# A change to a kernel

A Trainium2 kernel in raw Bass. Each change is traced through the code before it is run; then its result is given, and at the end why.

## The inputs

From the reference program:

~~~python
D_MODEL = 1024
BATCH = 1
SEQ = 256
DEPTH = 2
HEAD_DIM = 64
N_BRANCH = 4
ROPE_THETA = 500000.0
PARTIAL_ROT = HEAD_DIM // 4
Q_BLOCK = 128
NORM_EPS = 1e-6
DSA_HEADS = 4
IDX_HEADS = 8
IDX_DIM = 32
IDX_ROT = IDX_DIM // 4
DSA_TOPK_MAX = 256
SB_HEADS = 4
MOBA_HEADS = 4
MOBA_BLOCK = 256
MOBA_TOPK = 3
MOBA_Q_BLOCK = 64
MLA_HEADS = 4
MLA_Q_RANK = 256
MLA_KV_RANK = 128
MLA_NOPE = 64
MLA_ROPE = 32
MLA_V = 64
BRANCH_WIDTH = 4 * HEAD_DIM
D_FF = 4 * D_MODEL
IN_WIDTHS = (
    DSA_HEADS * HEAD_DIM, DSA_HEADS * HEAD_DIM, DSA_HEADS * HEAD_DIM,
    IDX_HEADS * IDX_DIM, IDX_DIM, IDX_HEADS,
    SB_HEADS * HEAD_DIM, SB_HEADS * HEAD_DIM, SB_HEADS * HEAD_DIM,
    MOBA_HEADS * HEAD_DIM, MOBA_HEADS * HEAD_DIM, MOBA_HEADS * HEAD_DIM,
    MLA_Q_RANK, MLA_KV_RANK, MLA_ROPE,
    N_BRANCH * D_MODEL,
)
N_IN = sum(IN_WIDTHS)
kernel_name = 'hybrid_gated_sparse_sb_moba_mla'
_drawn_inputs = setup_inputs
def setup_inputs(seed: int = 0) -> dict:
    key = jax.random.key(seed)
    ks = jax.random.split(key, 14)
    f32 = jnp.float32
    def nrm(k, shape, scale):
        return jax.random.normal(k, shape, f32) * scale
    return {
        'x': nrm(ks[0], (BATCH, SEQ, D_MODEL), 1.0),
        'norm_mix': 1.0 + nrm(ks[1], (DEPTH, D_MODEL), 0.05),
        'w_in': nrm(ks[2], (DEPTH, D_MODEL, N_IN), D_MODEL ** -0.5),
        'b_gate': nrm(ks[3], (DEPTH, N_BRANCH, D_MODEL), 0.1),
        'mla_q_norm': 1.0 + nrm(ks[4], (DEPTH, MLA_Q_RANK), 0.05),
        'mla_kv_norm': 1.0 + nrm(ks[5], (DEPTH, MLA_KV_RANK), 0.05),
        'w_uq': nrm(ks[6], (DEPTH, MLA_Q_RANK, MLA_HEADS * (MLA_NOPE + MLA_ROPE)), MLA_Q_RANK ** -0.5),
        'w_ukv': nrm(ks[7], (DEPTH, MLA_KV_RANK, MLA_HEADS * (MLA_NOPE + MLA_V)), MLA_KV_RANK ** -0.5),
        'w_branch': nrm(ks[8], (DEPTH, N_BRANCH, BRANCH_WIDTH, D_MODEL), BRANCH_WIDTH ** -0.5),
        'w_out': nrm(ks[9], (DEPTH, D_MODEL, D_MODEL), D_MODEL ** -0.5),
        'norm_mlp': 1.0 + nrm(ks[10], (DEPTH, D_MODEL), 0.05),
        'w_up': nrm(ks[11], (DEPTH, D_MODEL, D_FF), D_MODEL ** -0.5),
        'w_down': nrm(ks[12], (DEPTH, D_FF, D_MODEL), D_FF ** -0.5),
        'norm_final': 1.0 + nrm(ks[13], (D_MODEL,), 0.05),
    }
def setup_inputs(seed=0):
    import zlib
    import numpy as np
    out = dict(_drawn_inputs(seed))
    spreads = {}
    factors = {'mla_q_norm': 8.0, 'mla_kv_norm': 4.388}
    for name, (base, spread) in spreads.items():
        noise = np.random.default_rng([zlib.crc32(name.encode()), seed]).standard_normal(out[name].shape)
        drawn = base * np.exp(spread * noise) if base else spread * noise
        out[name] = jnp.asarray(drawn.astype(out[name].dtype))
    for name, factor in factors.items():
        out[name] = (out[name] * factor).astype(out[name].dtype)
    return out
~~~

## The kernel

This version passes the check below. Parts that the changes do not touch are left out, as marked.

~~~python
from contextlib import ExitStack
import concourse.bass as bass
from concourse import mybir
DEPTH, SEQ, D_MODEL, D_FF = 2, 256, 1024, 4096
P = 128
TT = SEQ // P
KT = D_MODEL // P
HEAD_DIM, N_BRANCH, HEADS = 64, 4, 4
IDX_HEADS, IDX_DIM, IDX_TOP = 8, 32, SEQ // 4
MLA_Q, MLA_KV, MLA_NOPE, MLA_ROPE = 256, 128, 64, 32
MLA_QK = MLA_NOPE + MLA_ROPE
NORM_EPS, ROPE_THETA = 1e-6, 500000.0
BW = HEADS * HEAD_DIM
GATE0 = 3016
GROUPS = [((1024, 296), (2856, 160)), ((2344, 512),), ((1320, 512),), ((512, 512),), ((1832, 512),), ((0, 512),)]
GROUP_W = [sum(w for _, w in parts) for parts in GROUPS]
IK, IW, SQ, CKV, KR, CQ, SK, IQ, MQ, MK, DQ, DK, ZW = 0, 32, 40, 296, 424, 456, 712, 968, 1224, 1480, 1736, 1992, 2248
QUARTERS = 4
CHUNKS = [("group", 0, quarter) for quarter in range(QUARTERS)]
CHUNKS += [("group", g, half) for g in range(1, 5) for half in range(2)] + [("uq",), ("ukv",)]
CHUNKS += [("group", 5, 0), ("group", 5, 1)]
CHUNKS += [("gate", j) for j in range(16)]
PROJ_ORDER = [1, 2, 3, 0]
# ... lines 24 to 26 left out
NCH = len(CHUNKS)
CW = 2048
C_GATE, C_BRANCH, C_OUT, C_MLP = 16, 32, 36, 40
RING = 3
FF_STEPS = D_FF // 256
def parts_of(g):
    return QUARTERS if g == 0 else 2
def chunk_width(c):
    kind = CHUNKS[c]
    if kind[0] == "group":
        return GROUP_W[kind[1]] * KT // parts_of(kind[1])
    return {"uq": 2 * HEADS * MLA_QK, "ukv": HEADS * 2 * MLA_NOPE}.get(kind[0], CW)
SMALL_AT = [0]
for _c in range(C_GATE):
    SMALL_AT.append(SMALL_AT[-1] + P * chunk_width(_c))
CONSTS = dict(ident=128, negsuf=128, negones=128, causal=128, past=128, rope=TT * 56, num=3)
CONST_AT, CONST_W = {}, 0
# ... lines 44 to 46 left out
NEG, TAKEN = -1.0e30, -3.0e38
GAIN_MIX, GAIN_MLP, GAIN_Q, GAIN_KV, GAIN_W = 0, 1024, 2048, 2304, 2432
def psum_plan():
    jobs, fills = {}, [0] * 8
    def add(job, bank):
        jobs[job] = (bank, fills[bank])
        fills[bank] += 1
    stream = [("hT", q) for q in range(4)]
    for g in range(5):
        stream += [("group", g, 0), ("group", g, 1)]
    stream += [("uq", 0), ("uq", 1), ("ukv", 0), ("ukv", 1), ("group", 5, 0), ("group", 5, 1)]
    stream += [("gate", j) for j in range(16)]
    stream += [("proj", n, q) for n in range(N_BRANCH) for q in range(4)]
    stream += [("out", half, tt) for half in range(2) for tt in range(TT)]
    stream += [("h2T", q) for q in range(4)]
    for n, job in enumerate(stream):
        add(job, n % 4)
    for j in range(FF_STEPS):
        add(("up", j), j % 3)
    for tt in range(TT):
        for half in range(2):
            add(("down", tt, half), 4 + 2 * tt + half)
    for n, name in enumerate(["sq", "ik", "ckv", "sk", "cq", "iq"]):
        add(("T", name), 4 + n % 4)
    for qt in (1, 0):
# ... lines 72 to 78 left out
            add(("PT", s), 6)
        if s % 2:
            add(("O", s // 2), 7)
    return jobs, fills
JOBS, FILLS = psum_plan()
def used_plan():
    plan, count = [], 0
    for kind in CHUNKS:
        fills = {"group": ("group", *kind[1:2], 1), "uq": ("uq", 1), "ukv": ("ukv", 1), "gate": kind,
                 "branch": ("proj", kind[-1], 3), "out": ("out", *kind[1:2], 1), "up": kind}.get(kind[0])
        if fills is None or (kind[0] in ("group", "out") and kind[2] < (parts_of(kind[1]) if kind[0] == "group" else 2) - 1):
            count += kind != ("down", FF_STEPS - 1)
            plan.append([None, count, None])
        else:
            b, turn = JOBS[fills]
            plan.append([b, turn + 1, FILLS[b]])
    return [(b, n, count if b is None else per) for b, n, per in plan], count
USED_BY, CHUNKS_USED = used_plan()
SQUARES, NORMED = 12, 12
NORMS, ROPES, POOL_LINKS, ACT_LINKS = 8, 6, 6 + 2 * 4 + 4, 8
def build(nc, x, w_small, w_big, gains, gate_bias, consts, out):
    F32, F32R, BF16 = mybir.dt.float32, mybir.dt.float32r, mybir.dt.bfloat16
    ALU, ACT, AX = mybir.AluOpType, mybir.ActivationFunctionType, mybir.AxisListType
    ctx = ExitStack()
    with ctx:
        def sb(name, shape, dt=F32, where=ctx):
            return where.enter_context(nc.sbuf_tensor(name, shape, dt))
        def sem(name):
            return ctx.enter_context(nc.semaphore(name))
# ... lines 108 to 117 left out
        aT_hi = sb("aT_hi", [P, KT, SEQ], F32R)
        aT_lo = sb("aT_lo", [P, KT, SEQ], F32R)
# ... lines 120 to 141 left out
        def piece(n, blocks=2):
            return qk_region[:, 512 * n:512 * n + 256 * blocks].rearrange("p (b t) -> p b t", t=SEQ)
# ... lines 144 to 160 left out
            xn = sb("xn", [P, TT, D_MODEL], where=third)
            act_sq = sb("act_sq", [P, 3, 512], where=third)
            uT_hi = sb("uT_hi", [P, 3, 512], F32R, where=third)
            uT_lo = sb("uT_lo", [P, 3, 512], F32R, where=third)
        bank = [ctx.enter_context(nc.psum_tensor(f"bank{n}", [P, 512], F32)) for n in range(8)]
        def const(name, a=0, b=None):
            at = CONST_AT[name]
            return cst[:, at + a:at + (CONSTS[name] if b is None else b)]
        ident, negsuf, negones, causal = (const(n) for n in ("ident", "negsuf", "negones", "causal"))
# ... lines 170 to 181 left out
        normed_ready = sem("normed_ready")
# ... lines 183 to 190 left out
        negmax_ready = sem("negmax_ready")
        probs_ready = sem("probs_ready")
        cum_done = sem("cum_done")
        first_of_pair = sem("first_of_pair")
        o_hi_ready = sem("o_hi_ready")
        gates_ready = sem("gates_ready")
        pool_sums = sem("pool_sums")
        merged_ready = sem("merged_ready")
        relu_ready = sem("relu_ready")
        u_hi_ready, u_lo_ready = sem("u_hi_ready"), sem("u_lo_ready")
        const_ready = sem("const_ready")
        stored = sem("stored")
        ONE = 1
        def wait_filled(e, l, job, more=0):
            b, turn = JOBS[job]
            e.wait_ge(filled[b], l * FILLS[b] + ONE + turn + 1 + more)
        def wait_drained(e, l, job, more=0):
            b, turn = JOBS[job]
            e.wait_ge(drained[b], l * FILLS[b] + ONE + turn + 1 + more)
        def wait_empty(e, l, job, more=0):
            b, turn = JOBS[job]
            e.wait_ge(drained[b], l * FILLS[b] + ONE + turn + more)
        def wait_read(e, l, jobs, empty=None):
            need = {}
            for job in jobs:
                b, turn = JOBS[job]
                need[b] = max(need.get(b, 0), turn + 1)
            if empty is not None:
                b, turn = JOBS[empty]
                need[b] = max(need.get(b, 0), turn)
            for b, turn in need.items():
                e.wait_ge(drained[b], l * FILLS[b] + ONE + turn)
        def wait_chunk_used(e, l, c, more=0):
            if CHUNKS[c][0] == "down" and CHUNKS[c][1] == FF_STEPS - 1:
                wait_filled(e, l, ("down", 1, 1))
                return
            signal, count, per_layer = USED_BY[c % NCH]
            e.wait_ge(chunk_used if signal is None else filled[signal],
                      l * per_layer + ONE + count - (per_layer if c < 0 else 0) + more)
        def wait_head_done(e, l, s):
            if s % 2:
                wait_filled(e, l, ("O", s // 2))
            else:
                e.wait_ge(first_of_pair, l * 8 + s // 2 + 1)
        def bank_of(job):
            return bank[JOBS[job][0]]
        def filled_of(job):
            return filled[JOBS[job][0]]
        def drained_of(job):
            return drained[JOBS[job][0]]
        def four(b):
            return b[:, :].rearrange("p (a t) -> p a t", t=P)
        def a_tiles(aT, q):
            return aT[:, 4 * (q % 2):4 * (q % 2) + 4, P * (q // 2):P * (q // 2) + P]
        def two(ap):
            return ap.rearrange("p (a t) -> p a t", t=SEQ)
        SB_KIND, MOBA_KIND, MLA_KIND, DSA_KIND = range(4)
        def head_scale(s):
            return float(MLA_QK) ** -0.5 if s // 4 == MLA_KIND else 1.0
        def group_pieces(g, tt, b):
            if g == 0:
                rep = b[:, 8:IDX_DIM].unsqueeze(1).to_broadcast([P, 4, IDX_DIM - 8])
                return [(ik_rep[:, tt, :, 8:IDX_DIM], rep), (zq[:, tt, IK:IK + GROUP_W[0]], b[:, 0:GROUP_W[0]])]
            if g in (4, 5):
                at = MQ if g == 4 else DQ
                return [(zq[:, tt, at:at + 512], b[:, :])]
            v, at, first = {1: (1, CQ, True), 2: (0, SK, False), 3: (2, IQ, True)}[g]
            a, c = (0, 256) if first else (256, 0)
            return [(values[:, tt, v, :], b[:, a:a + 256]), (zq[:, tt, at:at + 256], b[:, c:c + 256])]
        def evac_uq(e, l, tt):
            job = ("uq", tt)
            wait_filled(e, l, job)
            if tt == 0:
                e.activation(q_cat[:, tt, :], bank_of(job)[:, 0:384], ACT.Copy).then_inc(drained_of(job), 1)
            else:
                e.tensor_copy(q_cat[:, tt, :], bank_of(job)[:, 0:384]).then_inc(drained_of(job), 1)
        def evac_ukv(e, l, tt):
            job = ("ukv", tt)
# ... lines 269 to 272 left out
            if tt == 0:
                e.activation(k_to, kv[:, :, 0:MLA_NOPE], ACT.Copy)
                e.activation(v_to, kv[:, :, MLA_NOPE:128], ACT.Copy).then_inc(drained_of(job), 1)
            else:
                e.tensor_copy(k_to, kv[:, :, 0:MLA_NOPE])
                e.tensor_copy(v_to, kv[:, :, MLA_NOPE:128]).then_inc(drained_of(job), 1)
        block = ctx.enter_context(nc.Block())
        @block.sync
        def _(sp):
            def load(l, c):
                sp.wait_ge(lo_ready, l * NCH + c + 1)
                if c < C_GATE:
                    n = chunk_width(c)
                    src = w_small[l, SMALL_AT[c]:SMALL_AT[c + 1]].rearrange("(p n) -> p n", n=n)
                    sp.dma_start(stage[:, c % RING, 0:n], src).then_inc(loaded[c % RING], 16)
                else:
                    sp.dma_start(stage[:, c % RING, :], w_big[l, c - C_GATE, :, :]).then_inc(loaded[c % RING], 16)
            def load_mix_gain(l):
                sp.dma_start(gain[:, 0:GAIN_MLP], gains[l, 0:GAIN_MLP].partition_broadcast(P)).then_inc(mix_loaded, 16)
            def load_gains(l):
                sp.dma_start(gain[:, GAIN_MLP:], gains[l, GAIN_MLP:].partition_broadcast(P)).then_inc(gains_loaded, 16)
                sp.dma_start(bias[:, :], gate_bias[l, :, :]).then_inc(gains_loaded, 16)
            with sp.Fori(0, DEPTH) as l:
                load(l, 0)
                sp.wait_ge(x_loaded[1], 16)
                for c in range(1, 4):
                    load(l, c)
                sp.wait_ge(normed_ready, l * NORMED + 2)
                load_gains(l)
                for c in range(4, C_MLP + 3):
                    load(l, c)
                with sp.Fori(0, 4) as i:
                    for c in range(C_MLP + 3, C_MLP + 9):
                        sp.wait_ge(lo_ready, l * NCH + i * 6 + c + 1)
                        sp.dma_start(stage[:, c % RING, :], w_big[l, i * 6 + (c - C_GATE), :, :])\
                          .then_inc(loaded[c % RING], 16)
                for c in range(C_MLP + 27, NCH):
                    load(l, c)
                sp.wait_ge(normed_ready, l * NORMED + 4)
                load_mix_gain(l + 1)
            sp.wait_ge(normed_ready, DEPTH * NORMED + 2 * TT)
            sp.dma_start(out.rearrange("b (t p) d -> p (b t) d", p=P), xn[:, :, :]).then_inc(stored, 16)
            sp.wait_ge(stored, 16)
        @block.gpsimd
        def _(pool):
            pool.wait_ge(consts_loaded, 16)
            one = const("num", 2, 3).to_broadcast([P, P])
            pool.tensor_tensor(ident_bf[:, :], ident, one, ALU.mult)
            pool.tensor_tensor(causal_bf[:, :], causal, one, ALU.mult)
            pool.tensor_tensor(past_bf[:, :], const("past"), one, ALU.mult).then_inc(const_ready, 1)
            def norm_factor(l, n):
                halves = n in (0, 1, 6, 7)
# ... lines 325 to 337 left out
            NORM_LINK = {0: 0, 1: 2, 2: 6, 3: 7, 4: 8, 5: 9, 6: 14, 7: 16}
            ROPE_LINK = {"ik": 4, "kr": 5, "iq": 10, "m": 11, "mlaq": 12, "d": 13}
            def rope(l, name, src, heads, half, tab, dst=None, copies=1):
# ... lines 341 to 348 left out
                pool.tensor_tensor(tmp[2], x2, cos, ALU.mult)
                pool.tensor_tensor(tmp[3], x1, sin, ALU.mult).then_inc(pool_link, 1)
                pool.wait_ge(pool_link, l * POOL_LINKS + ROPE_LINK[name] + 1)
                if copies > 1:
# ... lines 353 to 356 left out
            def group_there(l, g):
                for tt in range(TT):
                    wait_drained(pool, l, (*g, tt))
            def heads_of(a, n, dim):
                return zq[:, :, a:a + n * dim].rearrange("p t (h d) -> p t h d", d=dim)
            with pool.Fori(0, DEPTH) as l:
# ... lines 363 to 381 left out
                for k in range(8):
                    wait_drained(pool, l, ("proj", 1 + k // 4, k % 4))
                    if k >= 4:
                        pool.wait_ge(pool_sums, l * 8 + k - 3)
# ... lines 386 to 392 left out
        def _(act):
            def split_hi(l, c, i=None):
                n, more = (chunk_width(c), 0) if i is None else (CW, i * (1 if CHUNKS[c - RING][0] == "up" else 3))
                act.wait_ge(loaded[c % RING], (l * (NCH // RING) + c // RING + 1 + (0 if i is None else i * 2)) * 16)
                wait_chunk_used(act, l, c - RING, more)
                act.activation(w_hi[:, c % RING, 0:n], stage[:, c % RING, 0:n], ACT.Copy).then_inc(hi_ready, 1)
            def x_squares(l, n, after):
                for half in range(2):
                    wait_drained(act, l, after(n % 2, half))
                    cols = slice(512 * half, 512 * half + 512)
                    act.activation(junk[n % 2][:, cols], x_sb[:, n % 2, cols], ACT.Square, scale=D_MODEL ** -0.5,
                                   accum_out=sumsq[:, n, half:half + 1]).then_inc(squares_ready, 1)
            def c_squares(l, n, tt, at, width):
                wait_drained(act, l, ("group", 0 if at == CKV else 1, tt))
                act.activation(small_junk[n - 2][:, 0:width], zq[:, tt, at:at + width], ACT.Square,
                               scale=float(width) ** -0.5, accum_out=sumsq[:, n, 0:1]).then_inc(squares_ready, 1)
            def a_hi(l, name, q):
                job = (name, q)
                wait_filled(act, l, job)
                act.activation(a_tiles(aT_hi, q), four(bank_of(job)), ACT.Copy).then_inc(a_hi_ready, 1)
            def evac_group(l, g):
                job = ("group", g, 0)
                wait_filled(act, l, job)
                b = bank_of(job)
                for k, (dst, src) in enumerate(group_pieces(g, 0, b)):
                    last = act.activation(dst, src, ACT.Copy)
                last.then_inc(drained_of(job), 1)
            def evac_t(l, name, dst, rows=P, scale=1.0):
                job = ("T", name)
                wait_filled(act, l, job)
                act.activation(dst, two(bank_of(job)[0:rows, :]), ACT.Copy, scale=scale).then_inc(drained_of(job), 1)
            def c_hi(l, name, a, n):
                job = ("T", name)
                wait_filled(act, l, job)
                act.activation(cT_hi[:, a:a + n, :], two(bank_of(job)[:, 0:256 * n]), ACT.Copy).then_inc(c_hi_ready, 1)
            def index_relu(l, qt):
                for r in range(4):
                    job = ("idx", qt, r)
                    n = 4 * (1 - qt) + r
                    wait_filled(act, l, job)
                    if n >= 2:
                        act.wait_ge(rel_used, l * 8 + n - 1)
                    w = 256 * (1 + qt)
                    act.activation(rel[:, n % 2, 0:w], bank_of(job)[:, 0:w], ACT.Relu,
                                   scale=float(IDX_DIM) ** -0.5).then_inc(drained_of(job), 1)
            def head_finish(l, s):
                if s >= 2:
                    wait_head_done(act, l, s - 2)
                if s // 4 == SB_KIND:
                    act.wait_ge(cum_done, l * 4 + s + 1)
                    act.activation(probsT[:, s % 2, :], bank_of(("S", s))[:, 0:384], ACT.Exp)\
                       .then_inc(drained_of(("S", s)), 1)
                else:
                    wait_filled(act, l, ("PT", s))
                    act.activation(probsT[:, s % 2, :], bank_of(("PT", s))[:, 0:384], ACT.Copy)\
                       .then_inc(drained_of(("PT", s)), 1)
            def head_start(l, s):
                S, pr = bank_of(("S", s)), probs[:, s % 2, :]
# ... lines 451 to 457 left out
                else:
                    act.wait_ge(negmax_ready, l * 12 + s - 3)
                    for qt, (a, b) in enumerate(((0, 128), (128, 384))):
                        last = act.activation(pr[:, a:b], S[:, a:b], ACT.Exp, bias=negmax[:, s % 2, qt:qt + 1],
                                              scale=head_scale(s), accum_out=rowsum[:, s % 2, qt:qt + 1])
                    last.then_inc(drained_of(("S", s)), 1)
            def gate_logits(l, j):
                job = ("gate", j)
                wait_filled(act, l, job)
                for f in range(2):
                    last = act.activation(gates[:, j, 256 * f:256 * f + 256], bank_of(job)[:, 256 * f:256 * f + 256],
                                          ACT.Identity, bias=bias[:, 2 * j + f:2 * j + f + 1])
                last.then_inc(drained_of(job), 1)
            def sigmoid(l, n):
                b = PROJ_ORDER[n]
                wait_drained(act, l, ("gate", 15))
                act.activation(gates[:, 4 * b:4 * b + 4, :], gates[:, 4 * b:4 * b + 4, :], ACT.Sigmoid)\
                   .then_inc(gates_ready, 1)
            def o_hi(l, p):
                wait_head_done(act, l, 2 * p + 1)
                act.activation(oT_hi[:, p, :], bank_of(("O", p))[:, 0:256], ACT.Copy).then_inc(o_hi_ready, 1)
            act.preload_act_table_set("sigmoid_and_others")
            for tt in range(TT):
                act.dma_start(x_sb[:, tt, :], x[0, P * tt:P * tt + P, :]).then_inc(x_loaded[tt], 16)
            act.dma_start(cst[:, :], consts).then_inc(consts_loaded, 16)
            act.dma_start(gain[:, 0:GAIN_MLP], gains[0, 0:GAIN_MLP].partition_broadcast(P)).then_inc(mix_loaded, 16)
            with act.Fori(0, DEPTH) as l:
                split_hi(l, 0)
# ... lines 486 to 546 left out
                    act.wait_ge(merged_ready, l * 4 + q + 1)
                    act.activation(aT_hi[:, 2 * q:2 * q + 2, :], merged[:, 2 * q:2 * q + 2, :], ACT.Copy)\
                       .then_inc(a_hi_ready, 1)
                for k in range(3):
                    split_hi(l, C_OUT + k + 2)
                for tt in range(TT):
                    x_squares(l, 6 + tt, lambda tt, half: ("out", half, tt))
                    if tt == 0:
                        split_hi(l, C_MLP + 1)
                    for q in (2 * tt, 2 * tt + 1):
                        a_hi(l, "h2T", q)
                split_hi(l, C_MLP + 2)
                def mlp(k, i=None):
                    more = 0 if i is None else i
                    job = ("up", k)
                    wait_filled(act, l, job, more)
                    act.activation(act_sq[:, k % 3, :], bank_of(job)[:, :], ACT.Relu).then_inc(relu_ready, 1)
                    if C_MLP + 3 + 2 * k < NCH:
                        split_hi(l, C_MLP + 3 + 2 * k, i)
                    wait_drained(act, l, job, more)
                    act.activation(uT_hi[:, k % 3, :], act_sq[:, k % 3, :], ACT.Copy).then_inc(u_hi_ready, 1)
                    if C_MLP + 4 + 2 * k < NCH:
                        split_hi(l, C_MLP + 4 + 2 * k, i)
                mlp(0)
                with act.Fori(0, 4) as i:
                    for k in (1, 2, 3):
                        mlp(k, i)
                for k in (13, 14, 15):
                    mlp(k)
            for tt in range(TT):
                x_squares(DEPTH, tt, lambda tt, half: ("down", tt, half))
        @block.vector
        def _(dve):
            links = [0]
            def link(ins):
                links[0] += 1
                ins.then_inc(dve_link, 1)
                dve.wait_ge(dve_link, links[0])
# ... lines 585 to 587 left out
            for b in range(4, 8):
                dve.memset(bank[b][:, :], 0.0).then_inc(filled[b], 1)
            def split_lo(l, c, i=None):
                n, more = (chunk_width(c), 0) if i is None else (CW, i * 6)
                dve.wait_ge(hi_ready, l * NCH + c + 1 + more)
                dve.tensor_tensor(w_lo[:, c % RING, 0:n], stage[:, c % RING, 0:n],
                                  w_hi[:, c % RING, 0:n].bitcast(F32), ALU.subtract).then_inc(lo_ready, 1)
            def residual(l, tt, half, job):
                wait_filled(dve, l, job)
                dve.wait_ge(x_loaded[tt], 16)
                xs = x_sb[:, tt, 512 * half:512 * half + 512]
                dve.tensor_tensor(xs, bank_of(job)[:, :], xs, ALU.add).then_inc(drained_of(job), 1)
            def x_norm(l, n, gain_at):
                dve.wait_ge(rstd_ready, l * NORMS + n + 1)
                if gain_at == GAIN_MIX:
                    dve.wait_ge(mix_loaded, l * 16 + 16)
                for half in range(2):
                    cols = slice(512 * half, 512 * half + 512)
                    dve.scalar_tensor_tensor(xn[:, n % 2, cols], x_sb[:, n % 2, cols], rstd[:, n:n + 1],
                                             gain[:, gain_at + 512 * half:gain_at + 512 * half + 512],
                                             ALU.mult, ALU.mult).then_inc(normed_ready, 1)
            def add_and_norm(l, name, jobs, first, gain_at, n, chunks=()):
                early = name == "h2T"
                for tt, half in ((0, 0), (1, 0), (0, 1)) if early else ((0, 0), (0, 1)):
                    residual(l, tt, half, jobs(tt, half))
                x_norm(l, first, gain_at)
                if not early:
                    residual(l, 1, 0, jobs(1, 0))
                if name is not None:
                    for q in range(2):
                        a_lo(l, name, q, n)
                residual(l, 1, 1, jobs(1, 1))
                for c in chunks[:-1]:
                    split_lo(l, c)
                x_norm(l, first + 1, gain_at)
                for c in chunks[-1:] if not early else ():
                    split_lo(l, c)
                if name is not None:
                    for q in (2, 3):
                        a_lo(l, name, q, n)
                if early:
                    split_lo(l, chunks[0])
            def c_norm_of(l, n, tt, at, to, width, gain_at):
                dve.wait_ge(rstd_ready, l * NORMS + n + 1)
                dve.scalar_tensor_tensor(c_norm[:, tt, to:to + width], zq[:, tt, at:at + width], rstd[:, n:n + 1],
                                         gain[:, gain_at:gain_at + width], ALU.mult, ALU.mult)\
                   .then_inc(normed_ready, 1)
            def a_lo(l, name, q, n):
                job = (name, q)
                dve.wait_ge(a_hi_ready, l * 12 + n + q + 1)
                dve.tensor_tensor(a_tiles(aT_lo, q), four(bank_of(job)), a_tiles(aT_hi, q).bitcast(F32),
                                  ALU.subtract).then_inc(drained_of(job), 1)
            def evac_group(l, g):
                job = ("group", g, 1)
                wait_filled(dve, l, job)
                for dst, src in group_pieces(g, 1, bank_of(job)):
                    last = dve.tensor_copy(dst, src)
                last.then_inc(drained_of(job), 1)
            def evac_t(l, name, dst, rows=P, w=512):
                job = ("T", name)
                wait_filled(dve, l, job)
                src = bank_of(job)[0:rows, 0:w]
                dve.tensor_copy(dst, two(src) if w == 512 else src).then_inc(drained_of(job), 1)
            def c_lo(l, name, a, n):
                job = ("T", name)
                dve.wait_ge(c_hi_ready, l * 2 + (1 if name == "ckv" else 2))
                dve.tensor_tensor(cT_lo[:, a:a + n, :], two(bank_of(job)[:, 0:256 * n]),
                                  cT_hi[:, a:a + n, :].bitcast(F32), ALU.subtract).then_inc(drained_of(job), 1)
            SPAN = {0: (0, 128), 1: (128, 384)}
            def index_scores(l, qt):
# ... lines 658 to 671 left out
            def top_round(n):
                for qt in (1, 0):
                    link(dve.max(top8[:, qt, :], score[n % 2][:, slice(*SPAN[qt])]))
                    link(dve.match_replace(score[1 - n % 2][:, slice(*SPAN[qt])], top8[:, qt, :],
                                           score[n % 2][:, slice(*SPAN[qt])], TAKEN))
            def index_mask():
                link(dve.tensor_scalar(score[1][:, :], score[0][:, :], TAKEN, NEG, ALU.not_equal, ALU.mult))
                dve.tensor_copy(dsa_mask[:, 128:256], score[1][:, 128:256])
                dve.tensor_tensor(dsa_mask[:, 0:128], score[1][:, 0:128], causal, ALU.add)
                dve.tensor_tensor(dsa_mask[:, 256:384], score[1][:, 256:384], causal, ALU.add).then_inc(mask_ready, 1)
            def head_max(l, s):
                S = bank_of(("S", s))
                wait_filled(dve, l, ("S", s))
                dve.reduce_max(rowmax[:, s % 2, 0:1], S[:, 0:128], AX.X)
                link(dve.reduce_max(rowmax[:, s % 2, 1:2], S[:, 128:384], AX.X))
                dve.tensor_scalar(negmax[:, s % 2, :], rowmax[:, s % 2, :], -head_scale(s), None, ALU.mult)\
                   .then_inc(negmax_ready, 1)
            def head_norm(l, s):
                wait_drained(dve, l, ("S", s))
                link(dve.reciprocal(rowinv[:, s % 2, :], rowsum[:, s % 2, :]))
                for qt in range(2):
                    a, b = SPAN[qt]
                    last = dve.tensor_scalar(probs[:, s % 2, a:b], probs[:, s % 2, a:b],
                                             rowinv[:, s % 2, qt:qt + 1], None, ALU.mult)
                last.then_inc(probs_ready, 1)
            def softplus(l, s):
                dve.wait_ge(ln_ready, l * 4 + s + 1)
                dve.scalar_tensor_tensor(probs[:, s % 2, :], bank_of(("S", s))[:, 0:384], 0.0, probs[:, s % 2, :],
                                         ALU.max, ALU.add).then_inc(probs_ready, 1)
            def o_lo(l, p):
                dve.wait_ge(o_hi_ready, l * 8 + p + 1)
                dve.tensor_tensor(oT_lo[:, p, :], bank_of(("O", p))[:, 0:256], oT_hi[:, p, :].bitcast(F32),
                                  ALU.subtract).then_inc(drained_of(("O", p)), 1)
# ... lines 705 to 720 left out
            def merged_lo(l, q):
                dve.wait_ge(a_hi_ready, l * 12 + 4 + q + 1)
                dve.tensor_tensor(aT_lo[:, 2 * q:2 * q + 2, :], merged[:, 2 * q:2 * q + 2, :],
                                  aT_hi[:, 2 * q:2 * q + 2, :].bitcast(F32), ALU.subtract)\
                   .then_inc(merged_lo_ready, 1)
            with dve.Fori(0, DEPTH) as l:
# ... lines 727 to 787 left out
                        merge(l, n, q)
                        if n == N_BRANCH - 1 and q >= 1:
                            merged_lo(l, q - 1)
                        if q == 3 and n == 0 or q == 0 and 1 <= n < N_BRANCH - 1:
                            split_lo(l, C_BRANCH + n + 2)
                merged_lo(l, 3)
                split_lo(l, C_BRANCH + 5)
                for k in range(3):
                    split_lo(l, C_OUT + k + 2)
                add_and_norm(l, "h2T", lambda tt, half: ("out", half, tt), 6, GAIN_MLP, 8, (C_MLP + 1,))
                split_lo(l, C_MLP + 2)
                def mlp(k, i=None):
                    more = 0 if i is None else i
                    job = ("up", k)
                    dve.wait_ge(relu_ready, l * FF_STEPS + k + 1 + 3 * more)
                    dve.scalar_tensor_tensor(act_sq[:, k % 3, :], bank_of(job)[:, :], 0.0, act_sq[:, k % 3, :],
                                             ALU.max, ALU.mult).then_inc(drained_of(job), 1)
                    if C_MLP + 3 + 2 * k < NCH:
                        split_lo(l, C_MLP + 3 + 2 * k, i)
                    dve.wait_ge(u_hi_ready, l * FF_STEPS + k + 1 + 3 * more)
                    dve.tensor_tensor(uT_lo[:, k % 3, :], act_sq[:, k % 3, :], uT_hi[:, k % 3, :].bitcast(F32),
                                      ALU.subtract).then_inc(u_lo_ready, 1)
                    if C_MLP + 4 + 2 * k < NCH:
                        split_lo(l, C_MLP + 4 + 2 * k, i)
                mlp(0)
                with dve.Fori(0, 4) as i:
                    for k in (1, 2, 3):
                        mlp(k, i)
                for k in (13, 14, 15):
                    mlp(k)
            add_and_norm(DEPTH, None, lambda tt, half: ("down", tt, half), 0, GAIN_MIX, 0)
        @block.tensor
        def _(pe):
            pe.wait_ge(const_ready, 1)
            def products(dst, a_hi, a_lo, b_hi, b_lo, start, stop):
                pe.matmul(dst, a_hi, b_lo, start=start, stop=False)
                pe.matmul(dst, a_hi, b_hi, start=False, stop=False)
                return pe.matmul(dst, a_lo, b_hi, start=False, stop=stop)
            def wait_chunk(l, c, i=None):
                pe.wait_ge(lo_ready, l * NCH + RING + c + 1 + (0 if i is None else i * 6))
            def weights(c, width):
                n = chunk_width(c)
                return [w[:, c % RING, 0:n].rearrange("p (k f) -> p k f", f=width) for w in (w_hi, w_lo)]
            def x_transposes(l, name, n, tt, later=0):
                for q in (2 * tt, 2 * tt + 1):
                    job = (name, q)
                    pe.wait_ge(normed_ready, l * NORMED + NORMED * later + n + q + 1)
                    wait_empty(pe, l, job, FILLS[JOBS[job][0]] * later)
                    for k in range(4):
                        at = P * (4 * (q % 2) + k)
                        last = pe.transpose(bank_of(job)[:, P * k:P * k + P], xn[:, tt, at:at + P], ident)
                    last.then_inc(filled_of(job), 1)
            def group_part(l, c, tt):
                _, g, part = CHUNKS[c]
# ... lines 842 to 854 left out
                if part == parts_of(g) - 1:
                    last.then_inc(filled_of(job), 1)
                elif tt == 1:
                    last.then_inc(chunk_used, 1)
            def latent(l, c, name, width, first, n):
                hi, lo = weights(c, width)
                wait_chunk(l, c)
                for tt in range(TT):
# ... lines 863 to 865 left out
                    for k in range(n):
                        last = products(bank_of(job)[:, 0:width], cT_hi[:, first + k, t], cT_lo[:, first + k, t],
                                        hi[:, k, :], lo[:, k, :], k == 0, k == n - 1)
                    last.then_inc(filled_of(job), 1)
            def transposes(l, name, blocks):
                job = ("T", name)
                wait_empty(pe, l, job)
                for n, block_of in enumerate(blocks):
                    for tt in range(TT):
                        src = block_of(tt)
                        last = pe.transpose(bank_of(job)[0:src.shape[1], 256 * n + P * tt:256 * n + P * tt + P], src, ident)
                last.then_inc(filled_of(job), 1)
            def z_blocks(at, n=2):
                return [lambda tt, a=at + P * k: zq[:, tt, a:a + P] for k in range(n)]
            def wait_group(l, g):
                for tt in range(TT):
                    wait_drained(pe, l, ("group", g, tt))
# ... lines 883 to 892 left out
            def head_operands(s):
                kind, h = s // 4, s % 4
                if kind == MLA_KIND:
                    return mla_qT[0:MLA_QK, h, :], mla_kT[0:MLA_QK, h, :]
                q, k = {SB_KIND: (sqT, skT), MOBA_KIND: (mqT, mkT), DSA_KIND: (dqT, dkT)}[kind]
                rows = slice(64 * (h % 2), 64 * (h % 2) + 64)
                return q[rows, h // 2, :], k[rows, h // 2, :]
# ... lines 900 to 926 left out
            def head_turn(l, s):
                pe.wait_ge(probs_ready, l * 16 + s + 1)
                pr = probs[:, s % 2, :]
                if s // 4 == SB_KIND:
                    S = bank_of(("S", s))
# ... lines 932 to 952 left out
            def one_tile(c, dst, a_hi, a_lo, k_tiles, tile):
                cols = slice(P * tile, P * tile + P)
                hi, lo = weights(c, chunk_width(c) // k_tiles)
                for k in range(k_tiles):
                    pe.matmul(dst, hi[:, k, cols], a_lo[:, k, :], start=k == 0, stop=False)
                    pe.matmul(dst, hi[:, k, cols], a_hi[:, k, :], start=False, stop=False)
                    last = pe.matmul(dst, lo[:, k, cols], a_hi[:, k, :], start=False, stop=k == k_tiles - 1)
                return last
            def two_tiles(c, job, a_hi, a_lo, k_tiles, first):
                for f in range(2):
                    last = one_tile(c, bank_of(job)[:, 256 * f:256 * f + 256], a_hi, a_lo, k_tiles, first + f)
                last.then_inc(filled_of(job), 1)
            x_transposes(0, "hT", 0, 0)
            with pe.Fori(0, DEPTH) as l:
# ... lines 967 to 1028 left out
                def out_product(c, tt, kk):
                    _, half, kh = CHUNKS[c]
                    hi, lo = weights(c, 512)
                    job, k, t = ("out", half, tt), 4 * kh + kk, slice(P * tt, P * tt + P)
                    last = products(bank_of(job)[:, :], aT_hi[:, k, t], aT_lo[:, k, t],
                                    hi[:, kk, :], lo[:, kk, :], k == 0, k == KT - 1)
                    if k == KT - 1:
                        last.then_inc(filled_of(job), 1)
                    return last
                for tt in range(TT):
# ... lines 1039 to 1052 left out
                            wait_chunk(l, c)
                        for kk in range(4):
                            if (tt, c, kk) == (1, C_OUT + 3, 2):
                                x_transposes(l, "h2T", 8, 0)
                            last = out_product(c, tt, kk)
                        if tt == 1 and c == C_OUT + 2:
                            last.then_inc(chunk_used, 1)
                def up(j, i=None):
                    more = 0 if i is None else i
                    c = C_MLP if j == 0 else C_MLP - 1 + 2 * j
                    wait_chunk(l, c, i)
                    wait_empty(pe, l, ("up", j), more)
                    two_tiles(c, ("up", j), aT_hi, aT_lo, KT, 0)
                def down_part(j, tt, half):
                    c = C_MLP + 2 + 2 * j if j < FF_STEPS - 1 else NCH - 1
                    hi, lo = weights(c, D_MODEL)
                    job = ("down", tt, half)
                    for k in range(2):
                        t = slice(256 * k + P * tt, 256 * k + P * tt + P)
                        cols = slice(512 * half, 512 * half + 512)
                        last = products(bank_of(job)[:, :], uT_hi[:, j % 3, t], uT_lo[:, j % 3, t],
                                        hi[:, k, cols], lo[:, k, cols], j == 0 and k == 0, j == FF_STEPS - 1 and k == 1)
                    if j == FF_STEPS - 1:
                        last.then_inc(filled_of(job), 1)
                    elif (tt, half) == (1, 1):
                        last.then_inc(chunk_used, 1)
                def wait_down(j, i=None):
                    wait_chunk(l, C_MLP + 2 + 2 * j if j < FF_STEPS - 1 else NCH - 1, i)
                    pe.wait_ge(u_lo_ready, l * FF_STEPS + j + 1 + (0 if i is None else 3 * i))
                def down(j, i=None):
                    wait_down(j, i)
                    for tt in range(TT):
                        for half in range(2):
                            down_part(j, tt, half)
                x_transposes(l, "h2T", 8, 1)
                for q in range(4):
                    wait_drained(pe, l, ("h2T", q))
                up(0)
                up(1)
                down(0)
                with pe.Fori(0, 4) as i:
                    for j in (1, 2, 3):
                        up(j + 1, i)
                        down(j, i)
                up(14)
                down(13)
                up(15)
                for tt in range(TT):
                    for j in (14, 15):
                        if tt == 0:
                            wait_down(j)
                        for half in range(2):
                            if (tt, j, half) == (1, 15, 1):
                                x_transposes(l, "hT", 0, 0, later=1)
                            down_part(j, tt, half)
_SHAPES = ["x", "w_small", "w_big", "gains", "gate_bias", "consts"]
def kernel(**inputs):
# ... lines 1110 to 1114 left out
    def tiles(a):
        return a.reshape(-1, P, a.shape[1]).transpose(1, 0, 2).reshape(P, -1)
# ... lines 1117 to 1153 left out
    def put(name, a):
        consts[:, CONST_AT[name]:CONST_AT[name] + CONSTS[name]] = a
# ... lines 1156 to 1170 left out
    for name, a in zip(_SHAPES, (w["x"], w_small, w_big, gains, bias, consts)):
        arrays[name] = np.ascontiguousarray(a)
        args.append(nc.dram_tensor(name, a.shape, mybir.dt.from_np(a.dtype), kind="ExternalInput").ap())
    args.append(nc.dram_tensor("out", (1, SEQ, D_MODEL), mybir.dt.float32, kind="ExternalOutput").ap())
# ... lines 1175 to 1178 left out
~~~

## The check

Each version is built for the chip and then run in the instruction-level simulator with its race detector on. The run must end, and the outputs must be finite and agree with the reference within bounds. A version can fail by a data race, a semaphore race, a deadlock, NaN or inf, wrong values, a read of memory that it has not written, or a refusal by the build. The simulator fills memory that was never written with NaN and refuses most reads of bytes that still belong to an earlier tile.

## Change 1, to the kernel above

~~~diff
--- before.py
+++ after.py
@@ -59,6 +59,7 @@
     stream += [("proj", n, q) for n in range(N_BRANCH) for q in range(4)]
     stream += [("out", half, tt) for half in range(2) for tt in range(TT)]
     stream += [("h2T", q) for q in range(4)]
+    stream += [("utok", tt, j) for tt in range(TT) for j in range(2)]
     for n, job in enumerate(stream):
         add(job, n % 4)
     for j in range(FF_STEPS):
@@ -85,7 +86,8 @@
     plan, count = [], 0
     for kind in CHUNKS:
         fills = {"group": ("group", *kind[1:2], 1), "uq": ("uq", 1), "ukv": ("ukv", 1), "gate": kind,
-                 "branch": ("proj", kind[-1], 3), "out": ("out", *kind[1:2], 1), "up": kind}.get(kind[0])
+                 "branch": ("proj", kind[-1], 3), "out": ("out", *kind[1:2], 1),
+                 "up": ("utok", 1, kind[-1]) if kind[-1] in (0, 1) else kind}.get(kind[0])
         if fills is None or (kind[0] in ("group", "out") and kind[2] < (parts_of(kind[1]) if kind[0] == "group" else 2) - 1):
             count += kind != ("down", FF_STEPS - 1)
             plan.append([None, count, None])
@@ -197,6 +199,7 @@
         pool_sums = sem("pool_sums")
         merged_ready = sem("merged_ready")
         relu_ready = sem("relu_ready")
+        tok_relu_ready = sem("tok_relu_ready")
         u_hi_ready, u_lo_ready = sem("u_hi_ready"), sem("u_lo_ready")
         const_ready = sem("const_ready")
         stored = sem("stored")
@@ -310,9 +313,10 @@
                     load(l, c)
                 sp.wait_ge(normed_ready, l * NORMED + 4)
                 load_mix_gain(l + 1)
-            sp.wait_ge(normed_ready, DEPTH * NORMED + 2 * TT)
-            sp.dma_start(out.rearrange("b (t p) d -> p (b t) d", p=P), xn[:, :, :]).then_inc(stored, 16)
-            sp.wait_ge(stored, 16)
+            for tt in range(TT):
+                sp.wait_ge(normed_ready, DEPTH * NORMED + 2 * tt + 2)
+                sp.dma_start(out[0, P * tt:P * tt + P, :], xn[:, tt, :]).then_inc(stored, 16)
+            sp.wait_ge(stored, 16 * TT)
         @block.gpsimd
         def _(pool):
             pool.wait_ge(consts_loaded, 16)
@@ -425,6 +429,10 @@
                 job = ("T", name)
                 wait_filled(act, l, job)
                 act.activation(cT_hi[:, a:a + n, :], two(bank_of(job)[:, 0:256 * n]), ACT.Copy).then_inc(c_hi_ready, 1)
+            def tok_relu(l, tt, j):
+                wait_filled(act, l, ("utok", tt, j))
+                act.activation(act_sq[:, tt, 256 * j:256 * j + 256], bank_of(("utok", tt, j))[:, 0:256], ACT.Relu)\
+                   .then_inc(tok_relu_ready, 1)
             def index_relu(l, qt):
                 for r in range(4):
                     job = ("idx", qt, r)
@@ -553,9 +561,22 @@
                     x_squares(l, 6 + tt, lambda tt, half: ("out", half, tt))
                     if tt == 0:
                         split_hi(l, C_MLP + 1)
+                    else:
+                        tok_relu(l, 0, 0)
+                        split_hi(l, C_MLP + 2)
+                        tok_relu(l, 0, 1)
                     for q in (2 * tt, 2 * tt + 1):
                         a_hi(l, "h2T", q)
-                split_hi(l, C_MLP + 2)
+                def u_hi(k):
+                    wait_filled(act, l, ("up", k))
+                    act.activation(uT_hi[:, k, :], bank_of(("up", k))[:, :], ACT.Copy).then_inc(u_hi_ready, 1)
+                tok_relu(l, 1, 0)
+                u_hi(0)
+                tok_relu(l, 1, 1)
+                split_hi(l, C_MLP + 3)
+                u_hi(1)
+                for c in (4, 5, 6):
+                    split_hi(l, C_MLP + c)
                 def mlp(k, i=None):
                     more = 0 if i is None else i
                     job = ("up", k)
@@ -567,11 +588,10 @@
                     act.activation(uT_hi[:, k % 3, :], act_sq[:, k % 3, :], ACT.Copy).then_inc(u_hi_ready, 1)
                     if C_MLP + 4 + 2 * k < NCH:
                         split_hi(l, C_MLP + 4 + 2 * k, i)
-                mlp(0)
                 with act.Fori(0, 4) as i:
-                    for k in (1, 2, 3):
+                    for k in (2, 3, 4):
                         mlp(k, i)
-                for k in (13, 14, 15):
+                for k in (14, 15):
                     mlp(k)
             for tt in range(TT):
                 x_squares(DEPTH, tt, lambda tt, half: ("down", tt, half))
@@ -606,6 +626,11 @@
                     dve.scalar_tensor_tensor(xn[:, n % 2, cols], x_sb[:, n % 2, cols], rstd[:, n:n + 1],
                                              gain[:, gain_at + 512 * half:gain_at + 512 * half + 512],
                                              ALU.mult, ALU.mult).then_inc(normed_ready, 1)
+            def tok_square(l, tt, j):
+                dve.wait_ge(tok_relu_ready, l * 4 + 2 * tt + j + 1)
+                sq = act_sq[:, tt, 256 * j:256 * j + 256]
+                dve.scalar_tensor_tensor(sq, bank_of(("utok", tt, j))[:, 0:256], 0.0, sq, ALU.max, ALU.mult)\
+                   .then_inc(drained_of(("utok", tt, j)), 1)
             def add_and_norm(l, name, jobs, first, gain_at, n, chunks=()):
                 early = name == "h2T"
                 for tt, half in ((0, 0), (1, 0), (0, 1)) if early else ((0, 0), (0, 1)):
@@ -617,16 +642,19 @@
                     for q in range(2):
                         a_lo(l, name, q, n)
                 residual(l, 1, 1, jobs(1, 1))
-                for c in chunks[:-1]:
+                for c in chunks[:1]:
                     split_lo(l, c)
                 x_norm(l, first + 1, gain_at)
-                for c in chunks[-1:] if not early else ():
+                if early:
+                    tok_square(l, 0, 0)
+                    tok_square(l, 0, 1)
+                for c in chunks[1:] if not early else ():
                     split_lo(l, c)
                 if name is not None:
                     for q in (2, 3):
                         a_lo(l, name, q, n)
                 if early:
-                    split_lo(l, chunks[0])
+                    split_lo(l, chunks[1])
             def c_norm_of(l, n, tt, at, to, width, gain_at):
                 dve.wait_ge(rstd_ready, l * NORMS + n + 1)
                 dve.scalar_tensor_tensor(c_norm[:, tt, to:to + width], zq[:, tt, at:at + width], rstd[:, n:n + 1],
@@ -794,12 +822,23 @@
                 split_lo(l, C_BRANCH + 5)
                 for k in range(3):
                     split_lo(l, C_OUT + k + 2)
-                add_and_norm(l, "h2T", lambda tt, half: ("out", half, tt), 6, GAIN_MLP, 8, (C_MLP + 1,))
-                split_lo(l, C_MLP + 2)
+                add_and_norm(l, "h2T", lambda tt, half: ("out", half, tt), 6, GAIN_MLP, 8, (C_MLP + 1, C_MLP + 2))
+                def u_lo(k):
+                    job = ("up", k)
+                    dve.wait_ge(u_hi_ready, l * FF_STEPS + k + 1)
+                    dve.tensor_tensor(uT_lo[:, k, :], bank_of(job)[:, :], uT_hi[:, k, :].bitcast(F32),
+                                      ALU.subtract).then_inc(drained_of(job), 1)
+                tok_square(l, 1, 0)
+                u_lo(0)
+                tok_square(l, 1, 1)
+                split_lo(l, C_MLP + 3)
+                u_lo(1)
+                for c in (4, 5, 6):
+                    split_lo(l, C_MLP + c)
                 def mlp(k, i=None):
                     more = 0 if i is None else i
                     job = ("up", k)
-                    dve.wait_ge(relu_ready, l * FF_STEPS + k + 1 + 3 * more)
+                    dve.wait_ge(relu_ready, l * (FF_STEPS - 2) + k - 1 + 3 * more)
                     dve.scalar_tensor_tensor(act_sq[:, k % 3, :], bank_of(job)[:, :], 0.0, act_sq[:, k % 3, :],
                                              ALU.max, ALU.mult).then_inc(drained_of(job), 1)
                     if C_MLP + 3 + 2 * k < NCH:
@@ -809,11 +848,10 @@
                                       ALU.subtract).then_inc(u_lo_ready, 1)
                     if C_MLP + 4 + 2 * k < NCH:
                         split_lo(l, C_MLP + 4 + 2 * k, i)
-                mlp(0)
                 with dve.Fori(0, 4) as i:
-                    for k in (1, 2, 3):
+                    for k in (2, 3, 4):
                         mlp(k, i)
-                for k in (13, 14, 15):
+                for k in (14, 15):
                     mlp(k)
             add_and_norm(DEPTH, None, lambda tt, half: ("down", tt, half), 0, GAIN_MIX, 0)
         @block.tensor
@@ -1059,7 +1097,7 @@
                             last.then_inc(chunk_used, 1)
                 def up(j, i=None):
                     more = 0 if i is None else i
-                    c = C_MLP if j == 0 else C_MLP - 1 + 2 * j
+                    c = C_MLP - 1 + 2 * j
                     wait_chunk(l, c, i)
                     wait_empty(pe, l, ("up", j), more)
                     two_tiles(c, ("up", j), aT_hi, aT_lo, KT, 0)
@@ -1084,12 +1122,43 @@
                     for tt in range(TT):
                         for half in range(2):
                             down_part(j, tt, half)
+                def tok_up(tt, j, within=None):
+                    job, (hi, lo) = ("utok", tt, j), weights(C_MLP + j, 256)
+                    t = slice(P * tt, P * tt + P)
+                    wait_chunk(l, C_MLP + j)
+                    wait_empty(pe, l, job)
+                    for k in range(KT):
+                        if j == 0 and k % 4 == 0:
+                            wait_drained(pe, l, ("h2T", 2 * tt + k // 4))
+                        if k == 4 and within is not None:
+                            within()
+                        last = products(bank_of(job)[:, 0:256], aT_hi[:, k, t], aT_lo[:, k, t],
+                                        hi[:, k, :], lo[:, k, :], k == 0, k == KT - 1)
+                    last.then_inc(filled_of(job), 1)
+                def u_transposes(j, tts):
+                    job = ("up", j)
+                    if 0 in tts:
+                        wait_empty(pe, l, job)
+                    for tt in tts:
+                        wait_drained(pe, l, ("utok", tt, j))
+                        for f in range(2):
+                            at = 256 * j + P * f
+                            last = pe.transpose(bank_of(job)[:, 256 * f + P * tt:256 * f + P * tt + P],
+                                                act_sq[:, tt, at:at + P], ident)
+                    if 1 in tts:
+                        last.then_inc(filled_of(job), 1)
+                for j in range(2):
+                    tok_up(0, j)
                 x_transposes(l, "h2T", 8, 1)
-                for q in range(4):
-                    wait_drained(pe, l, ("h2T", q))
-                up(0)
-                up(1)
-                down(0)
+                tok_up(1, 0)
+                u_transposes(0, (0,))
+                tok_up(1, 1, within=lambda: u_transposes(0, (1,)))
+                wait_down(0)
+                for tt in range(TT):
+                    for half in range(2):
+                        down_part(0, tt, half)
+                    if tt == 0:
+                        u_transposes(1, (0, 1))
                 with pe.Fori(0, 4) as i:
                     for j in (1, 2, 3):
                         up(j + 1, i)
~~~

### Trace

1. Hunks in order.
 - `psum_plan`: four jobs `("utok", tt, j)` join the stream over banks 0 to 3.
 - `used_plan`: the "used" signal of chunks up 0 and up 1 becomes the fill of `("utok", 1, j)`.
 - New semaphore `tok_relu_ready`.
 - SP tail: the output store becomes two DMAs on `stored`, waiting on `normed_ready`.
 - ACT: `tok_relu` (utok bank to `act_sq`), `u_hi` (up bank to `uT_hi`), reordered `split_hi`; `mlp(0)` is gone, the loop is k = 2, 3, 4 and the tail 14, 15.
 - DVE: `tok_square`, chunk order in `add_and_norm`, `u_lo` (up bank to `uT_lo`), the `relu_ready` count, the same new loop.
 - PE: `up` drops its j = 0 case; `tok_up` and `u_transposes` come in; `up(0)`, `up(1)`, `down(0)` are replaced.

2. Banks. The stream has 4 hT, 10 group, 6 uq/ukv/group 5, 16 gate, 16 proj, 4 out and 4 h2T jobs, 60 in all. The utok jobs are n = 60..63: (0,0) bank 0, (0,1) bank 1, (1,0) bank 2, (1,1) bank 3, turn 15 each. Then up(0), up(1), up(2) take banks 0, 1, 2 at turn 16, and up(3) bank 0 at turn 17. Each utok follows the h2T job in its bank (turn 14). `wait_empty` for up(0) needs utok(0,0) drained, which `tok_square(0,0)` supplies. These counts agree.

3. Chunk numbers. The old `up` gives up 0 = C_MLP, up 1 = C_MLP+1, and `wait_down` gives down 0 = C_MLP+2, so up 2 = C_MLP+3. NCH = 72. `split_hi(l, C_MLP + 3)` waits for chunk C_MLP by way of utok(1,0) in bank 2; C_MLP+4 by way of utok(1,1) in bank 3; C_MLP+5 by `chunk_used` of down 0; C_MLP+6 by the fill of up(2). Loop trips k = 2, 3, 4 split chunks 47..52, and the last trip (i = 3) 65..70. `mlp(14)` splits 71 and `mlp(15)` nothing. No chunk is missed or repeated, on ACT or on DVE.

4. Operands. `products(bank_of(job)[:, 0:256], aT_hi[:, k, t], ...)` yields tokens by 256 features in one bank. `pe.transpose` of fp32 `act_sq` with `ident` writes columns `256 * f + P * tt`, the layout that `down_part` reads as `256 * k + P * tt`. `tok_square` has one PSUM input and one SBUF input, within the limit of one PSUM tensor input on VectorE. The transposes inside `tok_up(1, 1)` go to bank 0 while the open accumulation is in bank 3; the Trainium skill's PSUM page confines a `first_mm` clear to one bank. Legal.

5. First half of the sequence in layer 0. PE: `tok_up(0,0)` waits for chunk 40 and h2T 0, 1 drained; `tok_up(0,1)` waits for chunk 41. DVE does `a_lo` 0 and 1, residual (1,1), `split_lo` 41, then `x_norm(7)`, so chunk 41 is there before `tok_square(0,0)` can block DVE. ACT does `split_hi` 41, `a_hi` 0 and 1, `x_squares(7)`, `tok_relu(0,0)`, `split_hi` 42, `tok_relu(0,1)`, `a_hi` 2 and 3. PE then transposes h2T 2, 3 after `x_norm(7)`. No cycle up to here. Whether `junk` shares bytes with `act_sq` rests on left-out lines and is not judged.

6. Second half. PE: `tok_up(1,0)` fills bank 2. ACT `tok_relu(1,0)` raises `tok_relu_ready` to 3, and DVE `tok_square(1,0)` waits for `l * 4 + 2 + 0 + 1` = 3. PE `u_transposes(0,(0,))`, then `tok_up(1,1)` with `u_transposes(0,(1,))` at k = 4, fills up(0). ACT `u_hi(0)` raises `u_hi_ready` to 1, and DVE `u_lo(0)` waits for 1 and passes. PE next meets `wait_down(0)`.

7. Is `wait_down(0)` met? Its lines lie between the hunks and are unchanged: `pe.wait_ge(u_lo_ready, l * FF_STEPS + j + 1 + ...)`, that is `u_lo_ready` >= 1 in layer 0. The new producer of `uT_lo[:, 0, :]` ends `ALU.subtract).then_inc(drained_of(job), 1)`. It raises `drained[0]`, not `u_lo_ready`. The deleted `mlp(0)` was what raised `u_lo_ready` for step 0, through `ALU.subtract).then_inc(u_lo_ready, 1)`.

8. Could another increment meet it? The only printed increment of `u_lo_ready` is in the DVE `mlp`, whose first k is now 2. DVE `mlp(2)` waits for `relu_ready` >= 0 * 14 + 2 - 1 = 1, from ACT `mlp(2)`, which waits for up(2) filled. PE issues `up(2)` in the loop, after `wait_down(0)` and the whole of down 0. The wait therefore sits in front of its own only source. An initial increment in the left-out DVE prologue is ruled out by the old count: each layer had 16 increments and step j waited for exactly `l * 16 + j + 1`, so a preset would have let down j start before `uT_lo` was written.

9. The other engines at that point. ACT passes `tok_relu(1,1)`, and `split_hi` 43 once its load lands, then stops in `u_hi(1)`: up(1) is filled by `u_transposes(1, (0, 1))`, which PE issues after the first two `down_part` calls. DVE passes `tok_square(1,1)` and `split_lo` 43, then stops in `u_lo(1)` on `u_hi_ready` >= 2. SP stops for lack of `lo_ready`. PE waits for DVE, DVE for ACT, and ACT for PE: a closed cycle.

10. Remaining places. `relu_ready` counts 14 per layer, matching `l * (FF_STEPS - 2) + k - 1`. `act_sq` slots 0 and 1 are rewritten by `mlp(3)` and `mlp(4)` on ACT only after `u_hi(1)` waited for both transposes. The store waits are `DEPTH * NORMED + 2` and `+ 4`, which suit two increments per `x_norm`. These are consistent, though the run would not get that far. Even without the stop in layer 0, the 14 increments per layer would leave the `l * FF_STEPS` count short.

11. Weighing. The fault in steps 7 to 9 holds on every schedule, in the first layer, since no increment reaches the waited semaphore. Nothing printed fails before it. The forecast is a hang at `wait_down(0)`.

Verdict before the run: it deadlocks (chance of passing: 3 in 100).

### Result

The version deadlocked.

~~~text
DeadlockException: Deadlock detected!
simulate(): machine quiescent with 32 timeline(s) still parked — deadlock:
  core 0 I-1589: parked on SemWait { wait: SyncWait { sync_type: semaphore, id: 112, ant_name: Some("filled1"), wait_mode: sem_ge_reg, wait_value: None, wait_reg: Some("Activation_tmp_1586") }, receive_overhead_ns: 8 }
  core 0 I-2530: parked on SemWait { wait: SyncWait { sync_type: semaphore, id: 150, ant_name: Some("u_hi_ready"), wait_mode: sem_ge_reg, wait_value: None, wait_reg: Some("DVE_tmp_2527") }, receive_overhead_ns: 7 }
  core 0 I-4957: parked on SemWait { wait: SyncWait { sync_type: semaphore, id: 151, ant_name: Some("u_lo_ready"), wait_mode: sem_ge_reg, wait_value: None, wait_reg: Some("PE_tmp_2720") }, receive_overhead_ns: 29 }
[cut]
~~~

## Trying a fix

Steps 7 to 9 found this fault. The PE line I-4957 is parked on `u_lo_ready`, the DVE line I-2530 on `u_hi_ready`, and the Activation line I-1589 on `filled1`, bank 1 of `("up", 1)`. The repair has `u_lo` raise `u_lo_ready` as well as `drained`; the message is cut there.

~~~diff
--- before.py
+++ after.py
@@ -827,6 +827,8 @@
                     job = ("up", k)
                     dve.wait_ge(u_hi_ready, l * FF_STEPS + k + 1)
-                    dve.tensor_tensor(uT_lo[:, k, :], bank_of(job)[:, :], uT_hi[:, k, :].bitcast(F32),
-                                      ALU.subtract).then_inc(drained_of(job), 1)
+                    for f, done in enumerate((drained_of(job), u_lo_ready)):
+                        cols = slice(256 * f, 256 * f + 256)
+                        dve.tensor_tensor(uT_lo[:, k, cols], bank_of(job)[:, cols], uT_hi[:, k, cols].bitcast(F32),
+                                          ALU.subtract).then_inc(done, 1)
                 tok_square(l, 1, 0)
                 u_lo(0)
~~~

Two half-width subtractions give `u_lo_ready` 2 + 14 = 16 increments per layer and leave one drain per fill. The drain comes before the second half, but PE passes `u_lo_ready` for steps 0 and 1 before `up(3)` and `up(4)` refill banks 0 and 1. The risk is a second fault that the stop hid, such as an overlap of `act_sq` declared in left-out lines or the changed chunk order in `add_and_norm`. A pass is more likely than not. Chance of passing: 76 in 100.

The patched version passed the check.

The pass confirms the missing `u_lo_ready` increment; the patched version was not run on a chip. The patch cures the fault: the count is 16 per layer again, and no part of the change is given up. It costs one more DVE instruction in each `u_lo`, and `drained` now rises before the second half is read, so banks 0 and 1 rest on PE having waited for `u_lo_ready` before it refills them. An alternative place was `wait_down`: it could wait for the drain of `("up", 0)` and `("up", 1)` in steps 0 and 1, and for `u_lo_ready` with a rebased count in the later steps.

## Why change 1 failed

The rule comes from the code: a semaphore wait passes only if some instruction that does not depend on it supplies the count. Before the change DVE's `mlp(0)` supplied it: its subtraction raised `u_lo_ready`, and it depended, directly or through ACT, on no PE instruction that comes after `wait_down(0)`.

A chip would be harmed: the Trainium skill's hang-debugging page lists unsatisfiable semaphore waits as a cause of hangs (not run).

The trace in hindsight. The forecast was right. Steps 7 to 9 decided it and hold. Recounted: 60 earlier stream jobs, utok turn 15, `NCH` = 72, last-trip chunks 65 to 70, and 14 `relu_ready` increments per layer all hold. Step 10's further fault, the short `l * FF_STEPS` base, is real in the failing version; the patched version keeps that base and restores the 16 increments. Step 8 inferred the missing preset of `u_lo_ready` from the old count, as the DVE prologue is partly left out; the result agrees. Step 5 left open whether `junk` overlaps `act_sq`; the deadlock alone did not settle that, and the patched version's pass shows no race there.

To carry over. When a change replaces the first trips of a pipelined loop with code that raises another semaphore, recount each consumer's wait on the old semaphore, both which trips still raise it and its per-layer base.
